# One hybrid block step: adaptive modulation, gated delta heads, convolutional feed-forward

A Trainium2 kernel in Tile, and a series of changes to it. Each change is traced through the code, then its result is given.

The kernel carries 640 tokens of width 2048 through a modulated projection, delta-rule heads, a spatial gating unit and a feed-forward stage, and writes `y` and `states`. The projection and feed-forward weights arrive by DMA on the sync queue into the three-slot `wraw` tag and are split into `hi` and `lo`; each call of `mm3` forms three products, each of two matmuls. The modulation vectors come from `c_pad` times `w_ada`: `ada_piece` accumulates into the single `psB` bank `pa`, `ada_finish` folds four row groups into columns, and `ada_mods` adds the bias. `Weave` is a cost model that runs while the kernel is written out; it decides when side generators are advanced between the matmuls of the main stream. Semaphores and slots follow from the accesses of each tile, and `hold` keeps users of the `pa` slot apart in the emitted order.

## The inputs

The reference program's inputs, by name, type and shape:

~~~text
x_prompt: float32 [1, 128, 2048]
x_sample: float32 [1, 512, 2048]
state_fwd: float32 [1, 1, 8, 128, 128]
state_bwd: float32 [1, 1, 8, 128, 128]
c: float32 [1, 2048]
c_ctx: float32 [2048]
w_ada: float32 [1, 2048, 12288]
b_ada: float32 [1, 12288]
norm1_w: float32 [1, 2048]
w_in: float32 [1, 2048, 6176]
conv_a_w: float32 [1, 1, 5, 3072]
a_log: float32 [1, 2, 8]
dt_bias: float32 [1, 2, 8]
gdn_norm_w: float32 [1, 128]
sgu_norm_w: float32 [1, 1024]
sgu_w: float32 [1, 8, 128, 128]
sgu_b: float32 [1, 8, 128]
w_out: float32 [1, 2048, 2048]
norm2_w: float32 [1, 2048]
w_up: float32 [1, 2048, 11264]
ffn_conv_w: float32 [1, 3, 3, 11264]
ffn_conv_b: float32 [1, 11264]
w_down: float32 [1, 5632, 2048]
final_norm_w: float32 [2048]
~~~

## The kernel

This version passes the check below. Parts that the changes do not touch are left out, as marked.

~~~python
from contextlib import ExitStack
import concourse.bass as bass
import concourse.tile as tile
from concourse import mybir
from concourse._compat import with_exitstack
F32 = mybir.dt.float32
F32R = mybir.dt.float32r
AF = mybir.ActivationFunctionType
ALU = mybir.AluOpType
PSUM = bass.MemoryType.PSUM
DRAM = bass.MemoryType.DRAM
D = 2048
KD = 16
TL, TC = 512, 128
T = TL + TC
HALF = 320
H = 8
NF = 44
EPS = 1e-6
CTX_OFF = 516
CONV_LEN = 644
ROWS, GW = 8, 64
NPAR = 5
SLACK = 0.0
CWAIT = 8.0
GAPF = 1.0
TSP = 384
NPE = 20
AB = 2
ADAV = 2.0
ADAG = 4.25
ADAG2 = 4.0
MMX = 8
BACK = 0.9
PELIM = 0.3
GQ = (1.7, 0.9, 0.9)
PCS = 4
WK = (2, 2, 2, 2)
SVAT = (1, 4)
LOG = False
PACK = (("ident", 128), ("b_ada", 6 * KD), ("n2w", KD), ("fnw", KD), ("sel", 2))
PACK2 = (("n1w", KD), ("dmask", 256), ("a_log", 16), ("dt_bias", 16), ("i16", 16), ("rmask", 2), ("lv", 32),
         ("od16", 16), ("conv_a", 120), ("gdn_w", 1), ("sgu_nw", 8))
class Light:
    def __init__(self, gen, deps=(), wait=0.0):
        self.gen, self.deps, self.wait = gen, deps, wait
        self.ready, self.done = None, None
def spans(ap):
    dims = list(ap.ap)
    row = 1
    for n in ap.tensor.shape[1:]:
        row *= n
    if dims[0][0] != row:
        return 0, row
    lo = ap.offset % row
    return lo, lo + 1 + sum(st * (n - 1) for st, n in dims[1:])
def width(ap):
    n = 1
    for a in ap.shape[1:]:
        n *= a
    return n
class Weave:
    def __init__(self):
        self.lights, self.tight = [], False
        self.busy = {}
        self.wr, self.rd, self.free, self.ring = {}, {}, {}, {}
        self.late = 0.0
    @property
    def t(self):
        return max(self.busy.get("PE", 0.0), self.late)
# ... lines 71 to 83 left out
    def ready(self, *aps):
        r = 0.0
        for ap in aps:
            nm = self._tile(ap)
            lo, hi = spans(ap)
            r = max([r] + [t + 0.1 for a, b, t, _ in self.wr[nm] if a < hi and lo < b])
        return r
    def idle(self, e):
        return self.busy.get(e, 0.0) - BACK
    def issue(self, e, outs, ins, cost, lat=0.0, hold=None):
        start = max(self.busy.get(e, 0.0), self.ready(*ins))
        for ap in outs:
            nm = self._tile(ap)
            lo, hi = spans(ap)
            start = max([start, self.free[nm]] + [t for a, b, t, f in self.rd[nm] + self.wr[nm] if a < hi and lo < b and f != e])
        end = start + cost + lat
        self.busy[e] = start + (cost if hold is None else hold)
        if e in ("SY", "G") and hold is not None:
            end = self.busy["DMA"] = max(start + lat, self.busy.get("DMA", 0.0)) + cost
            end += 0.6
        for m, aps in ((self.wr, outs), (self.rd, ins)):
            for ap in aps:
                nm = ap.tensor.name
                if ap.tensor.name not in m:
                    self._tile(ap)
                lo, hi = spans(ap)
                old = [x for x in m[nm] if lo <= x[0] and x[1] <= hi]
                m[nm] = [x for x in m[nm] if x not in old] + [(lo, hi, max([end] + [x[2] for x in old]), e)]
    def add(self, gen, deps=(), wait=0.0):
        x = Light(gen, deps, wait)
        self.lights.append(x)
        return x
    def _ready(self, x):
        if x.ready is None:
            if any(d.done is None for d in x.deps):
                return None
            x.ready = max([0.0] + [d.done for d in x.deps])
        return x.ready
    def _advance(self, x):
        try:
            x.ready = next(x.gen)
        except StopIteration:
            x.done = self.t
            self.lights.remove(x)
    def poll(self):
        again, t0 = True, self.t
        while again and self.t <= t0 + PELIM:
            again = False
            for x in self.lights:
                r = self._ready(x)
                if r is not None and r + (x.wait if self.tight else 0.0) <= self.t + SLACK:
                    self._advance(x)
                    again = True
                    break
    def finish(self, *xs):
        t0 = self.t
        while any(x.done is None for x in xs):
            rs = [(self._ready(x), n) for n, x in enumerate(self.lights)]
            r, n = min((r, n) for r, n in rs if r is not None)
            self.late = max(self.t, r)
            self._advance(self.lights[n])
        if LOG and self.t > t0 + 0.5:
            print(f"forced: {t0:.1f} -> {self.t:.1f}")
class Engine:
    def __init__(self, key, eng, wv):
        self.key, self.eng, self.wv, self.table = key, eng, wv, None
    def cost(self, name, kw, n, ptr, psum):
        if self.key == "G":
            return 1.05
# ... lines 153 to 163 left out
    def __getattr__(self, name):
        f = getattr(self.eng, name)
        def call(**kw):
# ... lines 167 to 171 left out
                self.wv.issue(self.key, outs, ins, size / 3.5e5, 1.4, 1.05 if self.key == "G" else 0.06)
            elif name == "matmul":
                m, n = width(kw["lhsT"]), width(kw["rhs"])
                if kw["lhsT"].dtype == F32R:
                    cost = (max(2 * m, n) + MMX) / 2400
                elif m == 32:
                    cost = 0.15 if n == 256 else 0.033
                else:
                    cost = max(4 * n / 2400, 0.1) + 0.006
                self.wv.issue(self.key, outs, ins, cost, 0.1)
            elif name == "transpose" and self.key == "PE":
                self.wv.issue(self.key, outs, ins, 0.11, 0.1)
            else:
                n = width(ins[0] if name == "tensor_reduce" else outs[0])
                ptr = sum(hasattr(kw.get(k), "tensor") for k in ("scalar", "scalar1", "scalar2", "bias", "scale"))
                self.wv.issue(self.key, outs, ins, self.cost(name, kw, n, ptr, any(x.tensor.space == PSUM for x in ins)))
            return f(**kw)
        return call
class Mark:
    def __init__(self, done=None):
        self.done = done
@with_exitstack
def hybrid_step_kernel(ctx: ExitStack, tc: tile.TileContext, i, o):
    nc = tc.nc
    wv = Weave()
    V, S, G = Engine("V", nc.vector, wv), Engine("S", nc.scalar, wv), Engine("G", nc.gpsimd, wv)
    PE, SY = Engine("PE", nc.tensor, wv), Engine("SY", nc.sync, wv)
    ctx.enter_context(tc.manual_schedule())
    const = ctx.enter_context(tc.tile_pool(name="const", bufs=1))
    actp = ctx.enter_context(tc.tile_pool(name="act", bufs=16))
    wp = ctx.enter_context(tc.tile_pool(name="w", bufs=3))
    dram = ctx.enter_context(tc.tile_pool(name="dram", bufs=1, space=DRAM))
    psA = ctx.enter_context(tc.tile_pool(name="psA", bufs=2, space=PSUM))
    ps1 = ExitStack()
    psG = ps1.enter_context(tc.tile_pool(name="psG", bufs=3, space=PSUM))
    psB = ps1.enter_context(tc.tile_pool(name="psB", bufs=1, space=PSUM))
    def gbank():
        return psG.tile([128, 512], F32, tag="g", name="g")
    def cload(name, shape):
        t = const.tile(shape, F32, name=name)
        SY.dma_start(out=t, in_=i[name])
        return t
    reqs = []
    def want(src, n):
        reqs.append((src, n))
    KP = 512
# ... lines 218 to 223 left out
    for m in range(NPAR, 32):
        for hf in range(2):
            want(i["w_h"][m, hf], KP)
        if m % 4 == 3 and m // 4 in SVAT:
            u = SVAT.index(m // 4)
            for pc in range(8):
                want(i["w_sv12"][u, pc], 272)
    for nm, n in (("w_u", 8), ("w_out", KD)):
        for m in range(n):
            for hf in range(2):
                want(i[nm][m, hf], KP)
    for g in range(NF // 4):
        for n in range(4):
            for m in (2 * (4 * g + n), 2 * (4 * g + n) + 1):
                for hf in range(2):
                    want(i["w_up"][m, hf], KP)
            if g and n == (3 if g == NF // 4 - 1 else 0):
                for dp in range(8):
# ... lines 242 to 246 left out
    def load_to(r):
        while nxt["raw"] <= min(r, len(reqs) - 1):
            src, n = reqs[nxt["raw"]]
            raw = wp.tile([128, 1024], F32, tag="wraw", name="wraw")
            SY.dma_start(out=raw[:, :2 * n], in_=src)
            raws[nxt["raw"]] = raw
            nxt["raw"] += 1
    def conv_to(p, late=None):
        while nxt["conv"] <= min(p, 2 * len(reqs) - 1):
# ... lines 256 to 259 left out
            if c < 2 * len(reqs) - KD or c >= 2 * len(reqs) - 3:
                hi = wp.tile([128, KP], F32R, tag="whi", name="whi", bufs=4)
                lo = wp.tile([128, KP], F32R, tag="wlo", name="wlo", bufs=4)
# ... lines 263 to 273 left out
    def piece():
        p = nxt["use"]
        nxt["use"] += 1
        conv_to(p + 2)
        load_to(p // 2 + 2)
        return pieces.pop(p)
    def new_act(k):
        return (actp.tile([128, T + 2], F32R, tag="ahi", name=f"ahi{k}"),
                actp.tile([128, T + 2], F32R, tag="alo", name=f"alo{k}"))
    def split(src, k):
        hi, lo = new_act(k)
        S.activation(out=hi[:, :T], in_=src, func=AF.Copy)
        V.tensor_tensor(out=lo[:, :T], in0=src, in1=hi[:, :T].bitcast(F32), op=ALU.subtract)
        return hi, lo
    def mm3(outs, wh, wl, xs, first, last, ext=0):
        for n, (a, b) in enumerate(((wl, xs[0]), (wh, xs[1]), (wh, xs[0]))):
            for hh in range(2):
                c = slice(hh * HALF, (hh + 1) * HALF + hh * ext)
                PE.matmul(out=outs[hh], lhsT=a, rhs=b[:, c], start=first and n == 0, stop=last and n == 2)
    def ahead():
        conv_to(nxt["use"] + 2)
    def kprod(outs, acts, k0, k1, first, last, ext=0):
        for k in range(k0, k1):
            if k % 4 == 0:
                hi, lo = piece()
            elif k % 4 == 2:
                ahead()
            c = slice(k % 4 * 128, (k % 4 + 1) * 128)
            mm3(outs, hi[:, c], lo[:, c], acts[k], first and k == k0, last and k == k1 - 1, ext)
            yield
    def pa_tile():
        pt = psA.tile([128, 2, 512], F32, tag="pA", name="pA")
        return pt, [pt[:, 0, :HALF], pt[:, 1, :HALF]]
    def proj(acts, k0=0, k1=KD, after=None):
        pt, outs = pa_tile()
        for k, _ in enumerate(kprod(outs, acts, k0, k1, True, True), k0):
            wv.poll()
            if after is not None:
                after(k)
        return pt
    c_pad = cload("c_pad", [128, KD, 32])
    S.activation(out=c_pad, in_=c_pad, func=AF.Silu)
    mods = const.tile([128, 6, KD, 2], F32, name="mods")
    scm = const.tile([128, 2, KD, 2], F32, name="scm")
    CH = [[(0, 2 * e), (0, 2 * e + 1), (1, 2 * e), (1, 2 * e + 1)] for e in range(8)]
# ... lines 319 to 321 left out
    acur = {"n": 0}
    aw = {}
    cs = {}
    def ada_load_to(p, pool, last):
        while acur["n"] <= min(p, last):
            n = acur["n"]
            w = pool.tile([128, 1024], F32, tag="wada", name="wada")
            SY.dma_start(out=w, in_=i["w_ada"][n // 8, n % 8])
            w = w.rearrange("p (a b) -> p a b", a=4 if n < 8 * NPE else 2)
            aw[n] = w
            acur["n"] += 1
    def ada_piece(pa, ch, pc):
        w = aw.pop(ch * 8 + pc)
        hf, kq = divmod(pc, 4)
        for a in range(4):
            PE.matmul(out=pa[32 * a:32 * a + 32, hf * 256:hf * 256 + 256], lhsT=c_pad[:, 4 * kq + a, :],
                      rhs=w[:, a, :], start=kq == 0, stop=kq == 3, skip_group_check=True)
    def ada_mods(ch, am):
        runs = [(0, 4)] if CH[ch][0][0] == CH[ch][3][0] else [(0, 2), (2, 4)]
        for a, b in runs:
            m, k0 = CH[ch][a]
            ks = slice(k0, k0 + b - a)
            sh = [128, b - a, 2]
            V.tensor_tensor(out=mods[:, m, ks, :],
                            in0=am[:, a:b, :],
                            in1=cs["b_ada"][:, m, ks].unsqueeze(2).to_broadcast(sh), op=ALU.add)
            if m in (1, 4):
                nw = cs["n1w" if m == 1 else "n2w"]
                V.scalar_tensor_tensor(out=scm[:, m // 4, ks, :], in0=mods[:, m, ks, :], scalar=1.0,
                                       in1=nw[:, ks].unsqueeze(2).to_broadcast(sh),
                                       op0=ALU.add, op1=ALU.mult)
    def ada_finish(pa, ch, pool):
        asb = pool.tile([128, 512], F32, tag="asb", name="asb")
        S.activation(out=asb, in_=pa, func=AF.Copy)
        def rest():
            for q in range(4):
                PE.matmul(out=pa[:, 2 * q:2 * q + 2], lhsT=asb[:, q * 128:(q + 1) * 128], rhs=cs["sel"],
                          start=True, stop=True)
            ada_mods(ch, pa[:, 0:8].rearrange("p (q r) -> p q r", r=2))
        rest.asb = asb
        return rest
    hold = [False, False]
    def ada_light(ch0, ch1, pool, spool, gap, first):
        ada_load_to(ch0 * 8 + 1, pool, ch1 * 8 - 1)
        yield wv.t + first
        for ch in range(ch0, ch1):
            while hold[0]:
                yield wv.t + 1.0
            hold[1] = True
            pa = psB.tile([128, 512], F32, tag="pa", name="pa")
            for pc in range(8):
                ada_load_to(ch * 8 + pc + 1, pool, ch1 * 8 - 1)
                yield wv.ready(aw[ch * 8 + pc], c_pad)
                ada_piece(pa, ch, pc)
                yield wv.t + (2.5 if hold[0] else gap)
            rest = ada_finish(pa, ch, spool)
            yield wv.ready(rest.asb)
            rest()
            hold[1] = False
            yield wv.t + gap
    def ada_vec(ch0, ch1, pool, spool, gap, first):
        ada_load_to(ch0 * 8 + AB - 1, pool, ch1 * 8 - 1)
        yield wv.t + first
        for ch in range(ch0, ch1):
            acc = spool.tile([128, 2, 512], F32, tag="aacc", name="aacc")
            for pc in range(8):
                ada_load_to(ch * 8 + pc + AB - 1, pool, ch1 * 8 - 1)
                w = aw.pop(ch * 8 + pc)
                yield wv.ready(w, c_pad)
                for a in range(2):
                    k = pc * 2 + a
                    for r in range(2):
                        if k == 0:
                            V.tensor_scalar(out=acc[:, r, :], in0=w[:, a, :], scalar1=c_pad[:, k, r:r + 1],
                                            scalar2=None, op0=ALU.mult)
                        else:
                            V.scalar_tensor_tensor(out=acc[:, r, :], in0=w[:, a, :], scalar=c_pad[:, k, r:r + 1],
                                                   in1=acc[:, r, :], op0=ALU.mult, op1=ALU.add)
                    yield max(wv.idle("V"), wv.t) + gap
            pm = psB.tile([128, 512], F32, tag="pa", name="pa")
            yield wv.ready(acc) + 4.0
            for q in range(4):
                for r in range(2):
                    PE.matmul(out=pm[:, 2 * q + r:2 * q + r + 1], lhsT=acc[:, r, q * 128:(q + 1) * 128],
                              rhs=cs["ones"][:, 0:1], start=True, stop=True)
            yield wv.ready(pm[:, 0:8])
            ada_mods(ch, pm[:, 0:8].rearrange("p (q r) -> p q r", r=2))
    def bcast_row(cols, get):
        a, b = get(), get()
        for c in range(5):
            PE.matmul(out=a[:, c * 128:(c + 1) * 128] if c < 4 else b[:, :128],
                      lhsT=cols[:, c:c + 1].to_broadcast([128, 128]), rhs=cs["ident"],
                      start=True, stop=True)
        return a, b
    def col_sums(acc, get):
        ps = get()
        for c in range(5):
            PE.matmul(out=ps[:, c:c + 1], lhsT=acc[:, c * 128:(c + 1) * 128], rhs=cs["ones"][:, 0:1],
                      start=True, stop=True)
        return ps
    def rsqrt5(ps, scale, eps, pool):
        r = pool.tile([128, 5], F32, tag="rs", name="rs")
        V.tensor_scalar(out=r, in0=ps[:, 0:5], scalar1=scale, scalar2=eps, op0=ALU.mult, op1=ALU.add)
        r2 = pool.tile([128, 5], F32, tag="rs2", name="rs2")
        G.tensor_tensor(out=r2, in0=r, in1=cs["mhalf"][:, 0:5], op=ALU.pow)
        return r2
    def sumsq(acc, src, first, pool, tag="sq"):
        if first:
            S.activation(out=acc, in_=src, func=AF.Square)
        else:
            sq = pool.tile([128, T], F32, tag=tag, name="sq")
            S.activation(out=sq, in_=src, func=AF.Square)
            V.tensor_tensor(out=acc, in0=acc, in1=sq, op=ALU.add)
    svss = const.tile([128, 5, 3], F32, name="svss")
    rsv = const.tile([128, 5], F32, name="rsv")
    def sv_outs(n, get):
        a0, _ = pa_tile()
        a1, _ = pa_tile()
        g = get()
        return [a0[:, 0, :n], a0[:, 1, :n], a1[:, 0, :n], a1[:, 1, :n], g[:, :n]]
    def sv_k(outs, k, acts, wts, n):
        hi, lo = wts
        for t in range(5):
            tk = slice(t * 128, (t + 1) * 128)
            xh, xl = acts[k][0][:, tk], acts[k][1][:, tk]
            PE.matmul(out=outs[t], lhsT=xh, rhs=lo, start=k == 0, stop=False)
            PE.matmul(out=outs[t], lhsT=xh, rhs=hi, start=False, stop=False)
            PE.matmul(out=outs[t], lhsT=xl, rhs=hi, start=False, stop=k == KD - 1)
            yield
    def sv_finish(outs, ci, col0, n, skip, get):
        for t in range(5):
            g = get()[:, :n]
            S.activation(out=g, in_=outs[t][:, skip:skip + n], func=AF.Gelu_apprx_tanh)
            G.dma_start(out=svd[:, t, col0:col0 + n], in_=g)
            S.activation(out=outs[t][:, skip:skip + n], in_=g, func=AF.Square, accum_out=svss[:, t, ci:ci + 1])
    mixd = dram.tile([KD, 128, T], F32, name="mixd")
    svd = dram.tile([128, 5, 1024], F32, name="svd")
    gcd = dram.tile([80, 128], F32, name="gcd")
    pard = dram.tile([NPAR, 128, 2, HALF], F32, name="pard")
    abr = const.tile([128, 5, 32], F32, name="abr")
    hs = []
    hd = ExitStack()
    const2 = hd.enter_context(tc.tile_pool(name="const2", bufs=1))
    with tc.tile_pool(name="start", bufs=1) as sp, tc.tile_pool(name="start2", bufs=2) as sp2, \
            tc.tile_pool(name="start7", bufs=6) as sp7:
        xs, xq = [], []
        for q in range(4):
            t = sp.tile([128, 4, T], F32, name=f"xq{q}")
            SY.dma_start(out=t, in_=i["xT"][:, q * 4:(q + 1) * 4, :])
            xq.append(t)
        for nm, pack, pool in (("pk", PACK, const), ("pk2", PACK2, const2)):
            pk = pool.tile([128, sum(n for _, n in pack)], F32, name=nm)
# ... lines 474 to 482 left out
        for nm, v, n in (("ones", 1.0, 128), ("half", 0.5, 8), ("mhalf", -0.5, 8)):
            cs[nm] = const.tile([128, n], F32, name=nm)
            nc.vector.memset(cs[nm], v)
        acc = sp.tile([128, T], F32, name="acc")
# ... lines 487 to 490 left out
        pa0 = psB.tile([128, 512], F32, tag="pa", name="pa")
# ... lines 492 to 496 left out
        bcs = sp.tile([128, T], F32, name="bcs")
# ... lines 498 to 501 left out
        def modulate_k(k):
            x = xs[k]
            if k > 1:
                V.tensor_tensor(out=x, in0=x, in1=bcs, op=ALU.mult)
            for seg, r in ((slice(0, TL), 0), (slice(TL, T), 1)):
                V.tensor_scalar(out=x[:, seg], in0=x[:, seg], scalar1=scm[:, 0, k, r:r + 1],
                                scalar2=mods[:, 0, k, r:r + 1], op0=ALU.mult, op1=ALU.add)
            hs.append(split(x, k))
        pend = []
        outs = None
        def half_tile(j):
            pt, po = pa_half()
            for _ in kprod(po, hs, 0, 8, True, True):
                yield
            par = wp.tile([128, 1024], F32, tag="wraw", name="par")[:, 0:T].rearrange("p (a b) -> p a b", a=2)
            for hh in range(2):
                S.activation(out=par[:, hh, :], in_=pt[hh][:, :HALF], func=AF.Copy)
            G.dma_start(out=pard[j], in_=par)
        def pa_half():
            pt = [gbank(), gbank()]
            return pt, [p[:, :HALF] for p in pt]
        gq = []
        def g0():
            gq.append(0)
            return xq[3].rearrange("p a b -> p (a b)")[:, 480 * len(gq) - 480:480 * len(gq)]
# ... lines 527 to 537 left out
        def work(n):
            for _ in range(n):
                while pend:
                    if next(pend[0], 1) is None:
                        break
                    pend.pop(0)
        for e in range(8):
            pa = psB.tile([128, 512], F32, tag="pa", name="pa") if e else pa0
# ... lines 546 to 565 left out
    for nm in ("gc", "ngc", "neg", "es", "egl", "beta"):
        gate[nm] = const2.tile([128, 5, 2, H], F32, name=nm)
    dmask = cs["dmask"]
    def gates():
        tmp = hp.tile([128, 2, 272], F32, tag="svg", name="gtmp").rearrange("p a b -> p (a b)")
        a, e, z, z2, p, gl = (tmp[:, 80 * n:80 * n + 80].rearrange("p (c x) -> p c x", c=5) for n in range(6))
        tri = hp.tile([128, 10, 128], F32, tag="DT", name="tri")[:, 0:4, :]
# ... lines 573 to 617 left out
        gr = hp.tile([128, 128], F32, tag="sqk", name="gr")[:80, :]
        V.tensor_copy(out=gr, in_=pt[:80, :128])
        G.dma_start(out=gcd, in_=gr)
    hp = hd.enter_context(tc.tile_pool(name="hd", bufs=1))
    hp2 = hd.enter_context(tc.tile_pool(name="hd2", bufs=2))
# ... lines 623 to 625 left out
    for n in range(2):
        pd = hp.tile([128, 648], F32, name=f"pad{n}")
        nc.gpsimd.memset(pd, 0.0)
        pads.append(pd)
    UF = hp.tile([128, 10, 128], F32, name="UF")
    nc.gpsimd.memset(UF, 0.0)
    T64 = hp.tile([128, 5, 64], F32, name="T64")
    nc.gpsimd.memset(T64, 0.0)
    npad = [0]
    def off(c):
        return c * 128 if c < 4 else CTX_OFF
    def blk(b):
        return slice(32 * b, 32 * b + 32)
# ... lines 639 to 642 left out
    def load_part(j):
        t = wp.tile([128, 1024], F32, tag="wraw", name="part")[:, 0:T].rearrange("p (a b) -> p a b", a=2)
        SY.dma_start(out=t, in_=pard[j])
        return t
    def out_gate(pt, sg, j, out):
        src = pt[:, :, :HALF]
        if j < NPAR:
            part = load_part(j)
            yield wv.ready(part)
            V.tensor_tensor(out=part, in0=src, in1=part, op=ALU.add)
            src = part
        S.activation(out=sg.rearrange("p (a b) -> p a b", a=2), in_=src, func=AF.Silu)
        out.done = wv.t
# ... lines 656 to 677 left out
    def delta_load(h):
        S0 = hp.tile([128, 2, 128], F32, tag="S0", name="S0", bufs=2)
        G.dma_start(out=S0, in_=i["states"][:, h].rearrange("d p e -> p d e"))
        R = hp.tile([128, 10, 128], F32, tag="LT", name="Rr")
        G.dma_start(out=R, in_=gcd[10 * h:10 * h + 10, :].rearrange("u t -> (u t)").unsqueeze(0)
                    .to_broadcast([128, 1280]).rearrange("p (u t) -> p u t", u=10))
        dload[h] = (S0, R)
    def delta(h, KQ, Vt, sg, vfree, tails, cl):
# ... lines 686 to 689 left out
        DT = hp.tile([128, 10, 128], F32, tag="DT", name="DT")
# ... lines 691 to 699 left out
        R = hp.tile([128, 8, 128], F32, tag="R", name="R")
# ... lines 701 to 704 left out
        Kt = hp.tile([128, 5, 128], F32, tag="Kt", name="Kt")
# ... lines 706 to 712 left out
        ssk = hp.tile([128, 5], F32, tag="ssk", name="ssk")
        sqk = hp.tile([128, 128], F32, tag="sqk", name="sqk")
# ... lines 715 to 720 left out
        nk = hp.tile([128, 5], F32, tag="nk", name="nk")
        G.tensor_tensor(out=nk, in0=ssk, in1=cs["half"][:, 0:5], op=ALU.pow)
        rk = hp.tile([128, 5], F32, tag="rk", name="rk")
        V.reciprocal(out=rk, in_=ssk)
        rb = hp.tile([128, 5, 2], F32, tag="rb", name="rb")
        V.tensor_tensor(out=rb, in0=beh, in1=rk.unsqueeze(2).to_broadcast([128, 5, 2]), op=ALU.mult)
        rbs = hp.tile([128, 5, 2], F32, tag="rbs", name="rbs")
# ... lines 728 to 731 left out
        Vn = hp.tile([128, 5, 128], F32, tag="Vn", name="Vn")
# ... lines 733 to 739 left out
        LT = hp.tile([128, 10, 128], F32, tag="LT", name="LT")
# ... lines 741 to 759 left out
        Ls = hp.tile([128, 10, 32], F32, tag="s1", name="Ls")
# ... lines 761 to 765 left out
        Ll = hp.tile([128, 10, 32], F32, tag="s3", name="Ll")
        V.transpose(out=Ll[:, 0::2, :], in_=Ls[:, 0::2, :])
        S.activation(out=Ll[:, 1::2, :], in_=Ls[:, 1::2, :], func=AF.Copy)
        Lr = hp.tile([128, 10, 32], F32, tag="s2", name="Lr")
        V.transpose(out=Lr, in_=Ll)
        Lc = hp.tile([128, 10, 16], F32, tag="Lc", name="Lc")
        od = od16.unsqueeze(1).to_broadcast([128, 10, 16])
        i16b = i16.unsqueeze(1).to_broadcast([128, 10, 16])
        tm = hp.tile([128, 10, 16], F32, tag="tm", name="tm")
# ... lines 775 to 778 left out
        W16 = hp.tile([128, 10, 16], F32, tag="W16", name="W16")
        S.activation(out=W16, in_=i16b, func=AF.Copy)
        def row(r):
            t = hp.tile([128, 10, 16], F32, tag="Lrow", name="Lrow", bufs=2)
            if r < 16:
                V.stream_shuffle(out=t[:, :, :r + 1], in_=Lc[:, :, :r + 1], mask=[r] * 16 + [16 + r] * 16)
            return t
# ... lines 786 to 794 left out
        scan = hp.tile([128, 20, 128], F32, tag="scan", name="scan")
        W = hp.tile([128, 10, 32], F32, tag="W", name="W")
        V.tensor_scalar(out=W[:, :, 0:16], in0=W16, scalar1=rmask[:, 0:1], scalar2=None, op0=ALU.mult)
        V.tensor_scalar(out=W[:, :, 16:32], in0=W16, scalar1=rmask[:, 1:2], scalar2=None, op0=ALU.mult)
        X = hp.tile([128, 10, 32], F32, tag="X", name="X")
        V.transpose(out=X, in_=W)
        yield wv.ready(X, Lr)
        def quads(a, b):
            ps = gbank()
            p3 = ps[:, 0:320].rearrange("p (u t) -> p u t", u=10)
            for u in range(10):
                for q in range(4):
                    PE.matmul(out=p3[blk(q), u, :], lhsT=a[blk(q), u, :], rhs=b[blk(q), u, :],
                              start=True, stop=True)
            return p3
        wv.tight = False
        p3 = quads(Lr, X)
        P = hp.tile([128, 10, 32], F32, tag="s1", name="P")
# ... lines 813 to 819 left out
        Tt = hp.tile([128, 10, 32], F32, tag="s2", name="Tt")
        Uu = hp.tile([128, 10, 32], F32, tag="s3", name="Uu")
# ... lines 822 to 833 left out
        Q = hp.tile([128, 5, 32], F32, tag="Q", name="Q")
# ... lines 835 to 866 left out
        Q6 = hp.tile([128, 5, 64], F32, tag="Q6", name="Q6")
# ... lines 868 to 881 left out
        nst = hp.tile([128, 2, 128], F32, tag="nst", name="nst")
        sts = {0: S0[:, 0, :], 7: S0[:, 1, :]}
        for s in range(5):
            cd = [(s, 0), (3 - s, 1)] if s < 4 else [(4, 0), (4, 1)]
            pss, rr, vds = [], [], []
            for c, d in cd:
                ps = gbank()
                pss.append(ps)
                if s < 4:
                    PE.matmul(out=ps[:, 0:128], lhsT=KQ[:, 0, off(c):off(c) + 128], rhs=sts[2 * c + d],
                              start=True, stop=True)
                    r = hp.tile([128, 128], F32, tag=f"r{d}", name="r")
# ... lines 894 to 900 left out
            for n, (c, d) in enumerate(cd):
                PE.matmul(out=pss[n][:, 128:256], lhsT=UF[:, 2 * c + d, :], rhs=rr[n], start=True, stop=True)
                if s != 3:
                    vd = hp.tile([128, 128], F32, tag=f"vd{d}", name="vd")
# ... lines 905 to 951 left out
    def sv_unit(u):
# ... lines 953 to 957 left out
        outs.append(psB.tile([128, 512], F32, tag="pa", name="pa")[:, :272])
# ... lines 959 to 964 left out
        for n, m in ((0, 3), (3, 2)):
            if n == 0:
                g = wp.tile([128, 1024], F32, tag="wraw", name="svg")[:, 0:816].rearrange("p (a b) -> p a b", a=3)
            else:
                g = hp.tile([128, 2, 272], F32, tag="svg", name="svg")
# ... lines 970 to 984 left out
    def sv_norm():
        yield wv.ready(svss)
        rs = hp.tile([128, 5], F32, name="rs_sv")
        V.tensor_reduce(out=rs, in_=svss, axis=mybir.AxisListType.X, op=ALU.add)
        V.tensor_scalar(out=rs, in0=rs, scalar1=1.0 / 1024, scalar2=EPS, op0=ALU.mult, op1=ALU.add)
        G.tensor_tensor(out=rsv, in0=rs, in1=cs["mhalf"][:, 0:5], op=ALU.pow)
        yield wv.ready(rsv)
# ... lines 992 to 994 left out
    for h in range(H):
        cl = []
        for j in range(4):
# ... lines 998 to 1002 left out
            if j == 0:
# ... lines 1004 to 1006 left out
                KQ = hp2.tile([128, 2, CONV_LEN], F32, tag="KQ", name="KQ")
                Vt = hp.tile([128, CONV_LEN], F32, tag="V", name="V")
                sg = hp2.tile([128, T], F32, tag="sg", name="sg")
# ... lines 1010 to 1032 left out
    def sgu(g, pt):
        ug = hp.tile([128, CONV_LEN], F32, tag="V", name="ug")[:, 0:T]
        S.activation(out=ug.rearrange("p (a b) -> p a b", a=2), in_=pt[:, :, :HALF], func=AF.Gelu_apprx_tanh)
        ugs[g].done = wv.t
        sv = wp.tile([128, 1024], F32, tag="wraw", name="sv")[:, 0:T].rearrange("p (t c) -> p t c", t=5)
        SY.dma_start(out=sv, in_=svd[:, :, g * 128:(g + 1) * 128])
        wb = hp2.tile([128, 2, 128], F32, tag="sgwb", name="sgwb")
# ... lines 1040 to 1058 left out
    EARLY = 5
    early, holds, ms, sgs, ugs = [], [], [], [], [Mark() for _ in range(8)]
    def early_alloc():
        t = hp2.tile([128, 2, CONV_LEN], F32, tag="KQ", name="mixe")
        early.extend(t[:, a, 0:T] for a in range(2))
        yield 0.0
    def mix_load():
        for t in (hp.tile([128, 20, 128], F32, tag="scan", name="mixh"), hp.tile([128, 10, 128], F32, tag="LT", name="mixh"),
                  hp.tile([128, 10, 128], F32, tag="DT", name="mixh"), UF):
            t = t.rearrange("p a b -> p (a b)").rearrange("p (a b) -> p a b", b=T)
            holds.extend(t[:, a, :] for a in range(t.shape[1]))
        t = hp2.tile([128, 2, CONV_LEN], F32, tag="KQ", name="mixh")
        holds.extend(t[:, a, 0:T] for a in range(2))
        holds.append(hp.tile([128, 5, 128], F32, tag="Kt", name="mixh").rearrange("p a b -> p (a b)"))
        holds.extend(early)
        holds.append(hp.tile([128, 5, 128], F32, tag="Vn", name="mixh").rearrange("p a b -> p (a b)"))
# ... lines 1075 to 1077 left out
    def mix_load2():
        for k in range(8, 8 + EARLY):
            (SY if k < 7 + EARLY else G).dma_start(out=holds[k], in_=mixd[k])
        yield 0.0
    def mix_split(k):
        if k < 14:
            ms.append(split(holds[k], k))
# ... lines 1085 to 1099 left out
    def mix_last(k):
        if k == 14:
            wv.finish(sgs[7])
            ms.append(split(holds[15], 15))
    pt0 = proj(ms, after=mix_last)
    hd.close()
    x1p = ctx.enter_context(tc.tile_pool(name="x1", bufs=1))
    fp = ctx.enter_context(tc.tile_pool(name="ff", bufs=1))
    fp2 = ctx.enter_context(tc.tile_pool(name="ff2", bufs=2))
    x1, h2 = [], []
    fcw = fp.tile([128, 2 * NF, 9], F32, name="fcw")
    SY.dma_start(out=fcw, in_=i["ffn_w"])
    fcb = fp.tile([128, 2 * NF], F32, name="fcb")
    SY.dma_start(out=fcb, in_=i["ffn_b"])
    NP = (ROWS + 2) * (GW + 2)
    fpads = []
    for n in range(2):
        pd = fp.tile([128, NP + TC + 2], F32, name=f"fpad{n}")
        nc.gpsimd.memset(pd, 0.0)
        fpads.append(pd)
    def residual(pt, k, m):
        x = x1[k]
        for seg, hh, b, r in ((slice(0, HALF), 0, slice(0, HALF), 0),
                              (slice(HALF, TL), 1, slice(0, TL - HALF), 0),
                              (slice(TL, T), 1, slice(TL - HALF, HALF), 1)):
            V.scalar_tensor_tensor(out=x[:, seg], in0=pt[hh][:, b], scalar=mods[:, m, k, r:r + 1],
                                   in1=x[:, seg], op0=ALU.mult, op1=ALU.add)
# ... lines 1127 to 1136 left out
    sh_hi, sh_lo = (fp.tile([128, KD, 2], F32R, name=f"sh{n}") for n in range(2))
    V.tensor_copy(out=sh_hi, in_=mods[:, 3])
    V.tensor_tensor(out=sh_lo, in0=mods[:, 3], in1=sh_hi.bitcast(F32), op=ALU.subtract)
    with tc.tile_pool(name="ada2", bufs=AB) as ap2, tc.tile_pool(name="ada1", bufs=1) as ap1:
        la = wv.add(ada_vec(NPE, 24, ap2, ap1, ADAV, 1.0))
        acc = fp.tile([128, T], F32, tag="bcs", name="acc")
        for k in range(KD):
            x = x1p.tile([128, T], F32, name=f"x1_{k}")
# ... lines 1145 to 1158 left out
    def norm2():
        yield wv.ready(acc) + 3.0
        r2 = rsqrt5(col_sums(acc, gbank), 1.0 / D, EPS, fp)
        yield wv.ready(r2) + 1.0
        bc = bcast_row(r2, gbank)
        bcs = fp.tile([128, T], F32, tag="bcs", name="bcs")
        S.activation(out=bcs[:, :TL], in_=bc[0], func=AF.Copy)
        S.activation(out=bcs[:, TL:], in_=bc[1][:, :TC], func=AF.Copy)
        bcss.append(bcs)
    ln2 = wv.add(norm2())
    with tc.tile_pool(name="gg", bufs=5) as ggp:
        def up(m, tag):
            pt, _ = pa_tile()
            for _ in kprod([pt[:, 0, :HALF], pt[:, 1, :HALF + 2]], h2, 0, KD, True, True, 2):
                wv.poll()
            acc = fp2.tile([128, T], F32, tag=tag, name=tag)
            return acc, wv.add(upconv(m, pt, acc), [ln2])
        def upconv(m, pt, acc):
# ... lines 1177 to 1180 left out
            wsh = fp2.tile([128, 2], F32, tag="wsh", name="wsh")
# ... lines 1182 to 1211 left out
        def gate_mul(n, gt, vl, out):
# ... lines 1213 to 1215 left out
            if NF - 4 < n < NF - 1:
                g = fp2.tile([128, T], F32, tag="gx", name="gx")
# ... lines 1218 to 1222 left out
            else:
                hi = ggp.tile([128, T], F32R, tag="ghi", name="ghi")
                lo = ggp.tile([128, T], F32R, tag="glo", name="glo")
# ... lines 1226 to 1230 left out
        def gated(n, out):
            gt, l1 = up(2 * n, "gt")
            vl, l2 = up(2 * n + 1, "vl")
            return wv.add(gate_mul(n, gt, vl, out), [l1, l2])
        def bank_d():
            return psD.tile([128, 512], F32, tag="d", name="d")
# ... lines 1237 to 1246 left out
        def y_norm(cols):
# ... lines 1248 to 1254 left out
            r = fp2.tile([128, 5], F32, tag="rs", name="rs")
            V.tensor_scalar(out=r[:, :m], in0=pt[:, 0, :m], scalar1=1.0 / D, scalar2=EPS, op0=ALU.mult, op1=ALU.add)
            r2 = fp2.tile([128, 5], F32, tag="rs2", name="rs2")
# ... lines 1258 to 1262 left out
            bc = fp2.tile([128, T], F32, tag="gt", name="rf")
# ... lines 1264 to 1266 left out
            for k in range(0, KD, w):
                if cols.stop < T:
                    y = wp.tile([128, 1024], F32, tag="wraw", name="y")
                else:
                    y = actp.tile([128, T + 2], F32R, tag=("ahi", "alo")[k // 2 % 2], name="y").bitcast(F32)
                y = y[:, :w * n].rearrange("p (a b) -> p a b", b=n)
                for a in range(w):
                    if (k + a) % 3 == 2:
                        G.tensor_tensor(out=y[:, a, :], in0=x1[k + a][:, cols], in1=bc[:, cols], op=ALU.mult)
                    else:
                        V.tensor_tensor(out=y[:, a, :], in0=x1[k + a][:, cols], in1=pt[:, 1, :n], op=ALU.mult)
                    yield wv.idle("V") + 0.6
                SY.dma_start(out=o["y"][:, k:k + w, cols], in_=y)
        def last_down(gs, ls):
            A, B = slice(0, TSP), slice(TSP, T)
            def part(d, cols, q0, q1):
                hi, lo = ws[d]
                for q in range(q0, q1):
                    c = slice(q * 128, (q + 1) * 128)
                    for n, (a, b) in enumerate(((lo[:, c], gs[q][0]), (hi[:, c], gs[q][1]), (hi[:, c], gs[q][0]))):
                        PE.matmul(out=outs[d], lhsT=a, rhs=b[:, cols], start=q + n == 0, stop=q + n == 5)
                    wv.poll()
            def post(d, cols):
                x, pt = x1[d], outs[d]
                for a, b, r in ((cols.start, min(cols.stop, TL), 0), (max(cols.start, TL), cols.stop, 1)):
                    if a < b:
                        V.scalar_tensor_tensor(out=x[:, a:b], in0=pt[:, a - cols.start:b - cols.start],
                                               scalar=mods[:, 5, d, r:r + 1], in1=x[:, a:b],
                                               op0=ALU.mult, op1=ALU.add)
                while adds:
                    adds.pop(0)()
                if d < 2:
                    S.activation(out=faccs[d][:, cols], in_=x[:, cols], func=AF.Square)
                else:
                    sq = fp2.tile([128, T], F32, tag="vl", name="sq") if d < KD - 1 else faccs[2]
                    S.activation(out=sq[:, cols], in_=x[:, cols], func=AF.Square)
                    acc = faccs[d % 2]
                    adds.append(lambda: (V if d % 2 else G).tensor_tensor(
                        out=acc[:, cols], in0=acc[:, cols], in1=sq[:, cols], op=ALU.add))
                S.activation(out=x[:, cols], in_=x[:, cols], func=AF.Copy, scale=cs["fnw"][:, d:d + 1])
                if d == KD - 1:
                    adds.pop(0)
            ws, outs, adds, late = {}, {}, [], []
            wv.finish(*ls)
            for d in range(KD):
                outs[d] = bank_d()[:, :TSP]
                ws[d] = piece()
# ... lines 1314 to 1320 left out
            ln = wv.add(y_norm(A), [Mark(wv.ready(faccs[0][:, A], faccs[1][:, A]))])
            for d in range(KD):
                outs[d] = bank_d()[:, :T - TSP]
                part(d, B, 0, 4)
# ... lines 1325 to 1327 left out
        for g in range(NF // 4):
            last = g == NF // 4 - 1
            cur = [], []
            for n in range(4):
                cur[1].append(gated(4 * g + n, cur[0]))
                if g == 0 and n == 0:
                    wv.finish(ln2)
                    ps1.close()
                    psD = ctx.enter_context(tc.tile_pool(name="psD", bufs=4, space=PSUM))
# ... lines 1337 to 1341 left out
        facc = fp.tile([128, T], F32, tag="bcs", name="facc")
        faccs = facc, fpads[0][:, 0:T], fpads[1][:, 0:T]
        last_down(*prev)
OUTS = {"y": (128, KD, T), "states": (2, H, 128, 128)}
def layout(**x):
    import numpy as np
    x = {k: np.asarray(v) for k, v in x.items()}
    f = np.float32
    A = {}
    xx = np.concatenate([x["x_sample"][0], x["x_prompt"][0]], axis=0)
    A["xT"] = xx.T.reshape(KD, 128, T).transpose(1, 0, 2)
    cp = np.zeros((D, 32), f)
    cp[:, 0] = x["c"][0]
    cp[:, 1] = x["c_ctx"]
    A["c_pad"] = cp.reshape(KD, 128, 32).transpose(1, 0, 2)
    wa = x["w_ada"][0].reshape(D, 6, D)
    cols = []
    for m in (0, 3):
        cols += [np.concatenate([wa[:, m, 256 * e:256 * e + 256], wa[:, m + 1, 256 * e:256 * e + 256]], axis=1)
                 for e in range(8)]
        cols += [wa[:, m + 2, 512 * s:512 * s + 512] for s in range(4)]
    A["w_ada"] = np.stack([
        w.reshape(4, 4, 128, 2, 256).transpose(3, 0, 2, 1, 4).reshape(8, 128, 1024) if n < NPE else
        w.reshape(8, 2, 128, 512).transpose(0, 2, 1, 3).reshape(8, 128, 1024) for n, w in enumerate(cols)])
    A["b_ada"] = x["b_ada"][0].reshape(6, KD, 128).transpose(2, 0, 1)
    for nm, src in (("n1w", x["norm1_w"][0]), ("n2w", x["norm2_w"][0]), ("fnw", x["final_norm_w"])):
        A[nm] = src.reshape(KD, 128).T
    w = x["w_in"][0]
    def tiles(w):
        n = w.shape[1] // 128
        return w.reshape(2, 8, 128, n, 128).transpose(3, 0, 2, 1, 4).reshape(n, 2, 128, 1024)
    A["w_h"] = tiles(w[:, :4096]).reshape(4, 8, 2, 128, 1024).transpose(1, 0, 2, 3, 4).reshape(32, 2, 128, 1024)
    A["w_u"] = tiles(w[:, 4128:5152])
    def rows(w):
        return w.reshape(8, 2, 128, w.shape[1]).transpose(0, 2, 1, 3).reshape(8, 128, -1)
    sv = w[:, 5152:]
    A["w_sv0"] = rows(np.concatenate([w[:, 4096:4128], sv[:, :480]], axis=1))
    A["w_sv12"] = np.stack([rows(sv[:, 480:752]), rows(sv[:, 752:])])
    A["conv_a"] = x["conv_a_w"][0, 0].reshape(5, 3, 8, 128).transpose(3, 2, 1, 0).reshape(128, 24, 5)
    A["a_log"] = np.broadcast_to(x["a_log"][0].reshape(1, 16), (128, 16))
    A["dt_bias"] = np.broadcast_to(x["dt_bias"][0].reshape(1, 16), (128, 16))
    A["states"] = np.stack([x["state_fwd"][0, 0], x["state_bwd"][0, 0]])
    A["gdn_w"] = x["gdn_norm_w"][0].reshape(128, 1)
    A["sgu_nw"] = x["sgu_norm_w"][0].reshape(8, 128).T
    A["sgu_wb"] = np.stack([x["sgu_w"][0].transpose(2, 0, 1),
                            np.broadcast_to(x["sgu_b"][0][None], (128, 8, 128))], axis=2)
    A["w_out"] = tiles(x["w_out"][0])
    u = tiles(x["w_up"][0])
    A["w_up"] = u.reshape(2, NF, 2, 128, 1024).transpose(1, 0, 2, 3, 4).reshape(2 * NF, 2, 128, 1024)
    A["w_down"] = x["w_down"][0].reshape(11, 4, 128, 8, 2, 128).transpose(0, 3, 2, 4, 1, 5).reshape(11, 8, 128, 1024)
    A["ffn_w"] = x["ffn_conv_w"][0].reshape(9, 2, NF, 128).transpose(3, 2, 1, 0).reshape(128, 2 * NF, 9)
    A["ffn_b"] = x["ffn_conv_b"][0].reshape(2, NF, 128).transpose(2, 1, 0).reshape(128, 2 * NF)
    n = np.arange(128)
    A["ident"] = np.eye(128)
    s = np.zeros((128, 2))
    for g in range(4):
        s[32 * g, 0] = s[32 * g + 1, 1] = 1
    A["sel"] = s
    j, t = n[:, None], n[None, :]
    A["tri"] = np.stack([j <= t, j >= t, j > t, j < t], axis=1)
    A["dmask"] = np.stack([np.where(j <= t, 0.0, -1e30), np.where(j >= t, 0.0, -1e30)], axis=1)
    A["i16"] = (n[:, None] % 16 == np.arange(16)[None, :])
    r = n % 32
    A["rmask"] = np.stack([r < 16, r >= 16], axis=1)
    A["od16"] = 1.0 - A["i16"]
    A["lv"] = (r[:, None] >= 16) & (np.arange(32)[None, :] < 16)
    for pk, pack in (("pk", PACK), ("pk2", PACK2)):
        A[pk] = np.concatenate([np.asarray(A.pop(nm), dtype=f).reshape(128, n) for nm, n in pack], axis=1)
    return {k: np.ascontiguousarray(v, dtype=f) for k, v in A.items()}
def kernel(**inputs):
    import numpy as np
    import concourse.bacc as bacc
    from concourse.bass_utils import run_bass_kernel_spmd
    arrays = layout(**inputs)
    nc = bacc.Bacc("TRN2", target_bir_lowering=False, num_devices=1)
    ins = {k: nc.dram_tensor(f"in_{k}", v.shape, F32, kind="ExternalInput").ap() for k, v in arrays.items()}
    outs = {k: nc.dram_tensor(f"out_{k}", s, F32, kind="ExternalOutput").ap() for k, s in OUTS.items()}
    with tile.TileContext(nc) as tc:
        hybrid_step_kernel(tc, ins, outs)
    r = run_bass_kernel_spmd(nc, [{f"in_{k}": v for k, v in arrays.items()}], core_ids=[0]).results[0]
    y = r["out_y"].transpose(2, 1, 0).reshape(T, D)
    st = r["out_states"]
    return y[None, TL:], y[None, :TL], st[None, None, 0], st[None, None, 1]
~~~

## The check

Each version is built for the chip and then run in the instruction-level simulator with its race detector on. The run must end, and the outputs must be finite and agree with the reference within bounds. A version can fail by a data race (a PSUM bank conflict among them), a semaphore race, a deadlock, NaN or inf, wrong values, a read of memory that it has not written, or a refusal by the build. The simulator fills memory that was never written with NaN and refuses most reads of bytes that still belong to an earlier tile. Tile gives a tile its slot at its first write; tiles of one tag take their slots in the order in which the code first writes them, while other ready work may be reordered; a deadlock over slots is found when the kernel is built.

## Change 1, to the kernel above

~~~diff
--- before.py
+++ after.py
@@ -354,10 +354,14 @@
         asb = pool.tile([128, 512], F32, tag="asb", name="asb")
         S.activation(out=asb, in_=pa, func=AF.Copy)
         def rest():
+            pm = pa
             for q in range(4):
-                PE.matmul(out=pa[:, 2 * q:2 * q + 2], lhsT=asb[:, q * 128:(q + 1) * 128], rhs=cs["sel"],
-                          start=True, stop=True)
-            ada_mods(ch, pa[:, 0:8].rearrange("p (q r) -> p q r", r=2))
+                PE.transpose(out=pm[:, q * 128:(q + 1) * 128], in_=asb[:, q * 128:(q + 1) * 128],
+                             identity=cs["ident"])
+            am = pool.tile([128, 4, 2], F32, tag="am", name="am")
+            V.tensor_reduce(out=am, in_=pm.rearrange("p (q g r) -> p q r g", q=4, g=4)[:, :, 0:2, :],
+                            axis=mybir.AxisListType.X, op=ALU.add)
+            ada_mods(ch, am)
         rest.asb = asb
         return rest
     hold = [False, False]
~~~

The change replaces the four matmuls against `sel` in `rest` with four transposes of `asb` over the whole bank, then a `tensor_reduce` into a new tile `am` that feeds `ada_mods`. Two things are to be checked: whether the view given to `tensor_reduce` sums exactly the four partial rows of each column, and whether the transposes overwrite `pa` only after `asb` has been copied from it.

`PE.transpose` puts element `[j, q * 128 + c]` of `asb` at partition `c`, column `q * 128 + j` of `pm`. `ada_piece` left the two condition rows of group `a` at rows `32 * a` and `32 * a + 1`. The view `"p (q g r) -> p q r g"` with `q=4, g=4` makes r 32 long, so its index is q·128 + g·32 + r. `[:, :, 0:2, :]` keeps r = 0 and 1, and the reduced innermost axis is `g`. Each element of `am` is thus the sum of rows r, 32 + r, 64 + r and 96 + r, the rows that `sel` marks.

`S.activation(out=asb, in_=pa, func=AF.Copy)` reads the whole bank in one instruction. Every transpose takes `in_` from `asb`, so it waits for that activation to complete, and by then `pa` has been read. The four outputs are separate 512-byte quarters. The Trainium skill's page "PSUM — Partial Sum Buffer" states that four such transposes may share a bank because nothing accumulates. `tensor_reduce` reads only columns they wrote.

Verdict: it passes the check.

Result: the version passed the check.

## Change 2, on top of change 1

~~~diff
--- before.py
+++ after.py
@@ -175,7 +175,7 @@
                 if kw["lhsT"].dtype == F32R:
                     cost = (max(2 * m, n) + MMX) / 2400
                 elif m == 32:
-                    cost = 0.15 if n == 256 else 0.033
+                    cost = n / 2400 if n == 512 else 0.033
                 else:
                     cost = max(4 * n / 2400, 0.1) + 0.006
                 self.wv.issue(self.key, outs, ins, cost, 0.1)
@@ -325,17 +325,17 @@
     def ada_load_to(p, pool, last):
         while acur["n"] <= min(p, last):
             n = acur["n"]
-            w = pool.tile([128, 1024], F32, tag="wada", name="wada")
-            SY.dma_start(out=w, in_=i["w_ada"][n // 8, n % 8])
-            w = w.rearrange("p (a b) -> p a b", a=4 if n < 8 * NPE else 2)
+            w = pool.tile([128, 2, 512], F32, tag="wada", name="wada")
+            SY.dma_start(out=w, in_=i["w_ada"][n // 8, n % 8].rearrange("p (a b) -> p a b", a=2))
             aw[n] = w
             acur["n"] += 1
     def ada_piece(pa, ch, pc):
         w = aw.pop(ch * 8 + pc)
-        hf, kq = divmod(pc, 4)
-        for a in range(4):
-            PE.matmul(out=pa[32 * a:32 * a + 32, hf * 256:hf * 256 + 256], lhsT=c_pad[:, 4 * kq + a, :],
-                      rhs=w[:, a, :], start=kq == 0, stop=kq == 3, skip_group_check=True)
+        for a in range(2):
+            k = pc * 2 + a
+            r = 32 * (k % 4)
+            PE.matmul(out=pa[r:r + 32, :], lhsT=c_pad[:, k, :], rhs=w[:, a, :],
+                      start=k < 4, stop=k >= 12, skip_group_check=True)
     def ada_mods(ch, am):
         runs = [(0, 4)] if CH[ch][0][0] == CH[ch][3][0] else [(0, 2), (2, 4)]
         for a, b in runs:
@@ -1364,9 +1364,7 @@
         cols += [np.concatenate([wa[:, m, 256 * e:256 * e + 256], wa[:, m + 1, 256 * e:256 * e + 256]], axis=1)
                  for e in range(8)]
         cols += [wa[:, m + 2, 512 * s:512 * s + 512] for s in range(4)]
-    A["w_ada"] = np.stack([
-        w.reshape(4, 4, 128, 2, 256).transpose(3, 0, 2, 1, 4).reshape(8, 128, 1024) if n < NPE else
-        w.reshape(8, 2, 128, 512).transpose(0, 2, 1, 3).reshape(8, 128, 1024) for n, w in enumerate(cols)])
+    A["w_ada"] = np.stack([w.reshape(8, 2, 128, 512).transpose(0, 2, 1, 3).reshape(8, 128, 1024) for w in cols])
     A["b_ada"] = x["b_ada"][0].reshape(6, KD, 128).transpose(2, 0, 1)
     for nm, src in (("n1w", x["norm1_w"][0]), ("n2w", x["norm2_w"][0]), ("fnw", x["final_norm_w"])):
         A[nm] = src.reshape(KD, 128).T
~~~

The change stores every `w_ada` piece as two K-slices of 512 columns, has `ada_piece` issue two 512-wide matmuls per piece, and updates the cost estimate. Two things are to be checked: whether slice `a` of piece `pc` in `layout` holds the rows that `c_pad[:, k, :]` multiplies, and whether `start=k < 4` opens each 32-partition group of `pa` once without disturbing the other groups.

`w.reshape(8, 2, 128, 512)` splits row pc·256 + a·128 + p, and `.transpose(0, 2, 1, 3)` stores it at piece pc, partition p, offset a·512. `ada_load_to` views the piece as `"p (a b) -> p a b", a=2`, so `w[:, a, :]` holds rows (2·pc + a)·128 + p. `c_pad[:, k, :]` holds rows k·128 + p, by `cp.reshape(KD, 128, 32).transpose(1, 0, 2)`. With `k = pc * 2 + a` both operands cover the same 128 rows.

Each matmul has 32 stationary columns and 512 moving ones, so it fills 32 partitions of one 2 KiB bank. With `r = 32 * (k % 4)`, the values k = 0, 1, 2, 3 open partitions 0, 32, 64 and 96 once each. The Trainium skill's page "PSUM — Partial Sum Buffer" limits the clearing to the bank in the 32-partition quadrants written, so opening 64 and 96 in piece 1 leaves 0 and 32 alone. Each quadrant then adds k + 4, k + 8 and k + 12: four terms in four groups, all 16 blocks, which `tensor_reduce` sums over `g`.

Verdict: it passes the check.

Result: the version passed the check.

## Change 3, on top of change 2

~~~diff
--- before.py
+++ after.py
@@ -38,7 +38,7 @@
 WK = (2, 2, 2, 2)
 SVAT = (1, 4)
 LOG = False
-PACK = (("ident", 128), ("b_ada", 6 * KD), ("n2w", KD), ("fnw", KD), ("sel", 2))
+PACK = (("ident", 128), ("b_ada", 6 * KD), ("n2w", KD), ("fnw", KD))
 PACK2 = (("n1w", KD), ("dmask", 256), ("a_log", 16), ("dt_bias", 16), ("i16", 16), ("rmask", 2), ("lv", 32),
          ("od16", 16), ("conv_a", 120), ("gdn_w", 1), ("sgu_nw", 8))
 class Light:
@@ -1364,7 +1364,9 @@
         cols += [np.concatenate([wa[:, m, 256 * e:256 * e + 256], wa[:, m + 1, 256 * e:256 * e + 256]], axis=1)
                  for e in range(8)]
         cols += [wa[:, m + 2, 512 * s:512 * s + 512] for s in range(4)]
-    A["w_ada"] = np.stack([w.reshape(8, 2, 128, 512).transpose(0, 2, 1, 3).reshape(8, 128, 1024) for w in cols])
+    A["w_ada"] = np.stack([
+        w.reshape(4, 4, 128, 2, 256).transpose(3, 0, 2, 1, 4).reshape(8, 128, 1024) if n < NPE else
+        w.reshape(8, 2, 128, 512).transpose(0, 2, 1, 3).reshape(8, 128, 1024) for n, w in enumerate(cols)])
     A["b_ada"] = x["b_ada"][0].reshape(6, KD, 128).transpose(2, 0, 1)
     for nm, src in (("n1w", x["norm1_w"][0]), ("n2w", x["norm2_w"][0]), ("fnw", x["final_norm_w"])):
         A[nm] = src.reshape(KD, 128).T
~~~

The change drops `sel` from `PACK` and makes `layout` pack the first `NPE` chunks of `w_ada` as four K-slices of 256 columns. Two things are to be checked: whether the order in which `layout` packs `w_ada` is the order in which `ada_load_to` and `ada_piece` read it, and whether no instruction still reads `cs["sel"]`.

For `n < NPE`, `reshape(4, 4, 128, 2, 256).transpose(3, 0, 2, 1, 4)` orders a chunk as column half, K-quad, partition, K-block in the quad, column. Piece pc = 4·hf + kq then holds, per partition, four runs of 256 values, run j being K-block 4·kq + j of column half hf. `ada_load_to` views the same 1024 values with `a=2`, so `w[:, a, :]` is runs 2a and 2a + 1, and `ada_piece` multiplies both by `c_pad[:, k, :]` with `k = pc * 2 + a`.

At pc = 0, a = 0, columns 256 to 511 receive K-block 1 of the first half times the vector of K-block 0. At pc = 4, a = 0, K-block 0 of the second half is multiplied by `c_pad[:, 8, :]` and added into columns 0 to 255. The sizes agree, so nothing refuses this.

As for `sel`, `rest` folds with `cs["ident"]` and `tensor_reduce`, and `ada_vec` with `cs["ones"]`. With `NPE = 20`, `mods` 0 to 4 are wrong, and `modulate_k` carries 0 and 1 into `hs`, which the first projections read.

Verdict: it gives wrong values.

Result: the version gave wrong values.

~~~text
output 0 (1, 128, 2048): relative error 1.308e+00 (under 2e-2 is asked for); farthest at (0, 94, 1158): 20.485349655151367 for -26.75313377380371
output 1 (1, 512, 2048): relative error 1.317e+00 (under 2e-2 is asked for); farthest at (0, 150, 287): 20.46869468688965 for -23.600078582763672
output 2 (1, 1, 8, 128, 128): relative error 7.601e-01 (under 2e-2 is asked for); farthest at (0, 0, 7, 6, 51): 1.94001042842865 for -0.04795980453491211
output 3 (1, 1, 8, 128, 128): relative error 8.122e-01 (under 2e-2 is asked for); farthest at (0, 0, 3, 28, 54): -0.29285335540771484 for 1.2502589225769043
~~~
